# A change to a kernel

A Trainium2 kernel in raw Bass. Each change is traced through the code before it is run; then its result is given, and at the end why.

## The inputs

From the reference program:

~~~python
D_MODEL = 1024
BATCH = 1
SEQ = 256
DEPTH = 2
EPS = 1e-6
SB_HEADS = 8
SB_HEAD_DIM = D_MODEL // 16
SB_WIDTH = SB_HEADS * SB_HEAD_DIM
SB_BLOCK = 128
GLA_HEADS = 4
GLA_DV = D_MODEL // 8
GLA_DK = GLA_DV // 2
GLA_KW = GLA_HEADS * GLA_DK
GLA_VW = GLA_HEADS * GLA_DV
GLA_GATE_RANK = 16
GLA_GATE_NORM = 16.0
GLA_CHUNK = 64
AB_SPLITS = [SB_WIDTH, 2 * SB_WIDTH, 3 * SB_WIDTH,
             3 * SB_WIDTH + GLA_KW, 3 * SB_WIDTH + 2 * GLA_KW,
             3 * SB_WIDTH + 2 * GLA_KW + GLA_VW,
             3 * SB_WIDTH + 2 * GLA_KW + 2 * GLA_VW]
AB_IN = 3 * SB_WIDTH + 2 * GLA_KW + 2 * GLA_VW + GLA_GATE_RANK
AB_MIX = SB_WIDTH + GLA_VW
SGU_WIDTH = 2 * D_MODEL
SGU_GROUPS = 8
SGU_GROUP_DIM = SGU_WIDTH // SGU_GROUPS
SGU_CHUNK = 128
PEER_HEADS = 8
PEER_TOPK = 16
N_KEYS = 128
N_EXPERTS = N_KEYS * N_KEYS
PEER_QDIM = 256
PEER_QHALF = PEER_QDIM // 2
PEER_TOKEN_BLOCK = 128
kernel_name = "hybrid_sb_gla_sgu_peer"
_drawn_inputs = setup_inputs
def setup_inputs(seed: int = 0) -> dict:
    key = jax.random.key(seed)
    ks = jax.random.split(key, 20)
    n_even = (DEPTH + 1) // 2
    n_odd = DEPTH // 2
    nrm = jax.random.normal
    f32 = jnp.float32
    return {
        "x": nrm(ks[0], (BATCH, SEQ, D_MODEL), f32),
        "norm_mix": 1.0 + 0.02 * nrm(ks[1], (DEPTH, D_MODEL), f32),
        "norm_ffn": 1.0 + 0.02 * nrm(ks[2], (DEPTH, D_MODEL), f32),
        "ab_w_in": nrm(ks[3], (n_even, D_MODEL, AB_IN), f32) * D_MODEL ** -0.5,
        "ab_w_alpha2": nrm(ks[4], (n_even, GLA_GATE_RANK, GLA_KW), f32) * GLA_GATE_RANK ** -0.5,
        "ab_b_alpha2": 0.1 * nrm(ks[5], (n_even, GLA_KW), f32),
        "ab_gla_norm": 1.0 + 0.02 * nrm(ks[6], (n_even, GLA_VW), f32),
        "ab_w_out": nrm(ks[7], (n_even, AB_MIX, D_MODEL), f32) * AB_MIX ** -0.5,
        "c_w_in": nrm(ks[8], (n_odd, D_MODEL, 2 * SGU_WIDTH), f32) * D_MODEL ** -0.5,
        "c_v_norm": 1.0 + 0.02 * nrm(ks[9], (n_odd, SGU_WIDTH), f32),
        "c_w_spatial": nrm(ks[10], (n_odd, SGU_GROUPS, SGU_CHUNK, SGU_CHUNK), f32) * SGU_CHUNK ** -0.5,
        "c_b_spatial": 1.0 + 0.02 * nrm(ks[11], (n_odd, SGU_GROUPS, SGU_CHUNK), f32),
        "c_w_out": nrm(ks[12], (n_odd, SGU_WIDTH, D_MODEL), f32) * SGU_WIDTH ** -0.5,
        "peer_w_q": nrm(ks[13], (DEPTH, D_MODEL, PEER_HEADS * PEER_QDIM), f32) * D_MODEL ** -0.5,
        "peer_subkeys": nrm(ks[14], (DEPTH, PEER_HEADS, 2, N_KEYS, PEER_QHALF), f32) * PEER_QHALF ** -0.5,
        "peer_u": nrm(ks[15], (DEPTH, N_EXPERTS, D_MODEL), f32) * D_MODEL ** -0.5,
        "peer_v": nrm(ks[16], (DEPTH, N_EXPERTS, D_MODEL), f32) * PEER_HEADS ** -0.5,
        "final_norm": 1.0 + 0.02 * nrm(ks[17], (D_MODEL,), f32),
    }
def setup_inputs(seed=0):
    import zlib
    import numpy as np
    out = dict(_drawn_inputs(seed))
    spreads = {}
    factors = {}
    for name, (base, spread) in spreads.items():
        noise = np.random.default_rng([zlib.crc32(name.encode()), seed]).standard_normal(out[name].shape)
        drawn = base * np.exp(spread * noise) if base else spread * noise
        out[name] = __import__('jax').numpy.asarray(drawn.astype(out[name].dtype))
    for name, factor in factors.items():
        out[name] = (out[name] * factor).astype(out[name].dtype)
    return out
~~~

## The kernel

This version passes the check below. Parts that the changes do not touch are left out, as marked.

~~~python
import concourse.bass as bass
from concourse import mybir
from collections import namedtuple
from contextlib import ExitStack
P = 128
NBLK = 2
T = P * NBLK
D = 1024
KT = D // P
CH = 512
EPS = 1e-6
SBH, SBD = 8, 64
GH, GDK, GDV, GC = 4, 64, 128, 64
RANK = 16
GATE_NORM = 16.0
SGW, SGG, SGC = 2048, 8, 256
PH, TOPK, NK = 8, 16, 128
NE = PH * TOPK
NEG = -1.0e30
LOWEST = -3.0e38
SLOTS = 10
STEPS = NE
PARTS = 4
PHEADS = PH // PARTS
PQ = 2 * PHEADS
WB = 4
BATCHES = 6
N_CONSTS = 2
N_MASKS = 14
IDENT_MASKS = 2
MIX_COLS, GLA_COLS, ALPHA_COLS, BIAS_COLS = 0, 2 * KT, 2 * KT + GH, 2 * KT + GH + 2
GAIN_COLS = BIAS_COLS + SGG
VNORM_COLS = GAIN_COLS + 3 * KT
N_COLS = VNORM_COLS + SGW // P
LAST_COL = 11
VNORM_COL = 14
def banks_of(kind, args):
    return {"TRANSPOSE": lambda: 2 * len(args[0]), "PROJQK": lambda: 4, "PROJV": lambda: NBLK,
            "RANK": lambda: 1, "ALPHA": lambda: 1, "GQ": lambda: 1, "GK": lambda: 1, "GG": lambda: 1, "GV": lambda: 1,
            "KD": lambda: 2, "GS": lambda: NBLK, "KV": lambda: 2 if args[0] == 0 else 1, "SOUT": lambda: 1,
            "GLAREAD": lambda: 1, "GLAT": lambda: 1,
            "VEC": lambda: 2, "VVEC": lambda: 2,
            "QPROD": lambda: 1, "QDOT": lambda: 1,
            "ZPROJ": lambda: 1, "MIXG": lambda: 1, "MIXT": lambda: 1, "MIXO": lambda: 1,
            }.get(kind, lambda: 0)()
TAKES = {"HTAKE": "TRANSPOSE", "STAKE": "SOUT", "GLATAKE": "GLAT", "QTAKE": "QPROD", "DTAKE": "QDOT", "QMORE": "QPROD", "ZMORE": "ZPROJ", "OMORE": "MIXO",
         "ZTAKE": "ZPROJ", "GTAKE": "MIXG", "TTAKE": "MIXT", "OTAKE": "MIXO"}
PIECES_OF = {"QMORE": 4, "ZMORE": 2, "OMORE": 2}
def first_chunk_holds(layer, m):
    return layer == 0 and m == 0
def chunks_of(kind, args):
    if kind == "QPROD":
        layer, b, m, heads = args
        return int(layer == 1 or (b == 0 and not first_chunk_holds(layer, m)))
    if kind in ("GG", "GV"):
        return int(kind == "GG" and args[0] == 0)
    return {"PROJQK": 2, "PROJV": 1, "GQ": 1, "WOUT": 2, "ZPROJ": 1, "MIXO": 2}.get(kind, 0)
def in_batch(i):
    if i < 2:
        return [(hd, 0, 0) for hd in range(4 * i, 4 * i + 4)]
    return [(hd, kb, 1) for hd in (2 * i - 4, 2 * i - 3) for kb in range(NBLK)]
STICK_BANK = (0, 1, 2, 3, 0, 1)
GAINS = ("ffn0", "ffn1", "final")
ALL = tuple(range(PHEADS))
TILES = 2 * PHEADS
Z_PIECES = 4
O_PIECES = 8
Z_ORDER = ((4, 5, 6, 7, 0, 1, 2, 3), (3, 2, 4, 5, 6, 7, 0, 1))
LOW_ROOMS = ((0, 1), (2, 3))
SCORES_ROOM, Z_HIGH_ROOM, Z_LOW_ROOM = 4, 5, 6
N_ROOMS = 7
TK_PARTS = 6
def gather_with(layer, b, *schedules):
    behind = {}
    for step, stage in (entry for schedule in schedules for entry in schedule):
        behind.setdefault(step, []).append(stage)
    out, at = [("ACC", layer, b)], 0
    for step in range(STEPS):
        if step in behind or step + 1 == STEPS:
            out.append(("GATHER", layer, b, at, step + 1))
            out += behind.get(step, [])
            at = step + 1
    return out
def transposed(norm, *blocks):
    return [("TRANSPOSE", blocks, norm), ("HTAKE", blocks, norm)]
def scored(layer, b, m, heads):
    q = (layer, b, m, heads)
    return [("QPROD", *q)] + [("QMORE", *q, i) for i in range(1, 2 * len(heads))] + [("QTAKE", *q), ("QDOT", *q)]
def projected(at, layer, b, m, gap=2):
    q = (layer, b, m, ALL)
    steps = [int(at + gap * i) for i in range(TILES)]
    done = steps[-1] + 1
    return ([(steps[0], ("QPROD", *q))] + [(steps[i], ("QMORE", *q, i)) for i in range(1, TILES)]
            + [(done, ("QTAKE", *q)), (done + 1, ("QDOT", *q)), (done + 3, ("DTAKE", *q))])
def ranked_now(layer, b, hd):
    out = [("TOPK", layer, b, hd, part) for part in range(TK_PARTS)]
    return out[:4] + [("GEXP", layer, b, hd)] + out[4:]
def ranked(at, layer, b, hd, gap=1):
    out = [(at + gap * part, ("TOPK", layer, b, hd, part)) for part in range(TK_PARTS)]
    return out[:4] + [(at + gap * 4, ("GEXP", layer, b, hd))] + out[4:]
def normed(at, name, b):
    vec = [(at + 1, ("VEC", name, b))] if name in GAINS else []
    return [(at, ("NORM", name, (b,)))] + vec + [(at + 1, ("NMEAN", name, b)), (at + 2, ("NSCALE", name, b))]
def normed_now(name, *blocks):
    return [("NORM", name, blocks)] + [(part, name, b) for b in blocks for part in ("NMEAN", "NSCALE")]
def mixed(at, b, k):
    return [(at, ("MIXG", b, k)), (at + 2, ("GTAKE", b, k)), (at + 3, ("MIXT", b, k)), (at + 5, ("TTAKE", b, k))]
def trunk_for(b, gap, order, between={}):
    out = [(0, ("QKEYS", 1))] if b == 0 else []
    out += [(1, ("ADD", 0, b))] + normed(2, "mix1", b) + [(5, ("TRANSPOSE", (b,), "mix1")), (6, ("HTAKE", (b,), "mix1"))]
    at = 7
    for j in order:
        steps = [int(at + gap * q) for q in range(Z_PIECES)]
        out += [(steps[0], ("ZPROJ", b, j))] + [(steps[q], ("ZMORE", b, j, q)) for q in range(1, Z_PIECES)]
        end = steps[-1]
        at += gap * Z_PIECES
        out += [(end + 1, ("ZTAKE", b, j))]
        if j == 7:
            out += [(end + 2, ("VNORM", b)), (int(at), ("VVEC", b, 0)), (end + 4, ("VMEAN", b)), (end + 5, ("VSCALE", b, 0))]
        elif j < 4:
            if j == 0:
                out += [(int(at), ("VVEC", b, 1)), (int(at) + 1, ("VSCALE", b, 1))]
            if order[0] == 4:
                out += mixed(end, b, j)
            elif j == 0:
                for i, k in enumerate((2, 3, 0)):
                    out += mixed(int(at) + 2 + 2 * i, b, k)
            elif j == 1:
                out += mixed(end + 1, b, j)
        if j in between:
            out += projected(at, 1, *between[j], gap)
            at += gap * TILES
    for n in range(2):
        steps = [int(at + gap * q) for q in range(O_PIECES)]
        out += [(steps[0], ("MIXO", b, n))] + [(steps[q], ("OMORE", b, n, q)) for q in range(1, O_PIECES)]
        at += gap * O_PIECES
        out += [(steps[-1] + 2, ("OTAKE", b, n))]
    at = steps[-1] + 2
    out += normed(at + 1, "ffn1", b) + [(at + 4, ("TRANSPOSE", (b,), "ffn1")), (at + 5, ("HTAKE", (b,), "ffn1"))]
    return sorted(out + projected(at + 5, 1, b, 0, 1.5) + ranked(at + 14, 1, b, 0), key=lambda entry: entry[0])
def ranks_for(b):
    return (ranked(0, 1, b, 1) + projected(1, 1, b, 1, 1.5) + ranked(12, 1, b, 2, 2) + ranked(25, 1, b, 3, 2)
            + ranked(39, 1, b, 4, 2) + ranked(52, 1, b, 5, 2) + ranked(68, 1, b, 6, 2) + ranked(83, 1, b, 7, 2))
def parts_for(b):
    return ranks_for(b) + projected(25, 1, b, 2) + projected(53, 1, b, 3)
def parts_of_layer0():
    out = [(0, ("SOUT", 1)), (1, ("STAKE", 1)), (1, ("GLASTAT", 1)), (2, ("GLAMEAN", 1)), (3, ("GLAOUT", 1)),
           (4, ("GLAT", 1)), (5, ("GLATAKE", 1)), (6, ("SPATIAL",)), (20, ("CAUSAL",))]
    out += [(step, ("OUT", 1, n, q)) for n, steps in enumerate(((2, 3, 6, 7), (4, 5, 8, 9))) for q, step in enumerate(steps)]
    out += ranked(0, 0, 0, 1) + [(10, ("OADD", 1))] + normed(11, "ffn0", 1)
    out += [(15, ("TRANSPOSE", (1,), "ffn0")), (16, ("HTAKE", (1,), "ffn0"))]
    return (out + projected(12, 0, 0, 1, 1) + ranked(20, 0, 0, 2) + projected(17, 0, 1, 1, 3) + ranked(26, 0, 0, 3)
            + projected(27, 0, 0, 2) + projected(35, 0, 1, 2, 4) + ranked(38, 0, 0, 4, 2) + projected(39, 0, 0, 3)
            + ranked(49, 0, 0, 5, 2) + projected(49, 0, 1, 3, 4) + ranked(61, 0, 0, 6, 2) + projected(65, 0, 1, 0, 4)
            + ranked(73, 0, 0, 7, 2) + ranked(85, 0, 1, 0, 2) + ranked(97, 0, 1, 1, 2) + ranked(109, 0, 1, 2, 2)
            + ranked(121, 0, 1, 3))
def rest_of_layer0():
    return ranked(4, 0, 1, 4, 2) + ranked(18, 0, 1, 5, 2) + ranked(32, 0, 1, 6, 2) + ranked(46, 0, 1, 7, 2)
PLAN = ([("COLS",)] + normed_now("mix0", 0) + normed_now("mix0", 1) + transposed("mix0", 0, 1)
        + [("PROJQK",), ("STICKZ", 0), ("STICKZ", 1), ("SOFT", 0), ("SOFTLN", 0), ("LOG", 0), ("SOFT", 1), ("SOFTLN", 1),
           ("LOG", 1), ("PROJV",), ("RANK",), ("QKEYS", 0), ("STICKE", 0), ("ALPHA",), ("STICKE", 1), ("GQ",), ("GK",),
           ("GG", 0), ("KD",), ("GG", 1), ("GS",), ("GV", 0), ("WOUT",), ("SOUT", 0), ("STAKE", 0), ("KV", 0),
           ("OUT", 0, 0, 0), ("OUT", 0, 0, 1), ("GLAREAD", 0), ("OUT", 0, 1, 0), ("OUT", 0, 1, 1),
           ("GLASTAT", 0), ("GLAMEAN", 0), ("GLAOUT", 0), ("GLAT", 0), ("GLATAKE", 0), ("OUT", 0, 0, 2), ("OUT", 0, 0, 3), ("OUT", 0, 1, 2), ("OUT", 0, 1, 3),
           ("VEC", "ffn0", 0), ("STICKZ", 2), ("STICKZ", 3), ("OADD", 0), *normed_now("ffn0", 0),
           ("TRANSPOSE", (0,), "ffn0"), ("HTAKE", (0,), "ffn0")]
        + scored(0, 0, 0, (0,)) + [("DTAKE", 0, 0, 0, (0,)), ("STICKZ", 4), ("STICKZ", 5), ("SOFT", 2, 3, 4, 5)]
        + ranked_now(0, 0, 0)
        + [("SOFTLN", 2, 3, 4, 5), ("GV", 1), ("LOG", 2, 3, 4, 5)] + scored(0, 0, 0, (1,))[:-1]
        + [("STICKE", 2), ("STICKE", 3), ("KV", 1), ("QDOT", 0, 0, 0, (1,)), ("DTAKE", 0, 0, 0, (1,)),
           ("STICKE", 4), ("STICKE", 5), ("GLAREAD", 1)]
        + gather_with(0, 0, parts_of_layer0())
        + gather_with(0, 1, trunk_for(0, 1.9, Z_ORDER[0]), rest_of_layer0())
        + gather_with(1, 0, ranks_for(0), trunk_for(1, 1.6, Z_ORDER[1], {4: (0, 2), 0: (0, 3)}))
        + gather_with(1, 1, [(1, ("ADD", 1, 0))], parts_for(1), normed(14, "final", 0) + [(16, ("STORE", 0))])
        + [("FINISH",)])
IDS_ORDER = {stage[1:]: k for k, stage in enumerate(s for s in PLAN if s[0] == "GEXP")}
Place = namedtuple("Place", "bank chunk x_writes banks")
def walk():
    bank = chunk = x_writes = 0
    banks, chunks = {}, {}
    for kind, *args in PLAN:
        first = (TAKES[kind], *args[:PIECES_OF.get(kind, len(args))]) if kind in TAKES else (kind, *args)
        banks[kind, *args] = banks[first] if kind in TAKES else bank
        if first == (kind, *args):
            shared = kind == "QPROD" and args[0] == 0 and args[1] == 1 and args[2] > 0
            chunks[first] = chunks["QPROD", 0, 0, *args[2:]] if shared else chunk
        yield kind, args, Place(banks[kind, *args], chunks.get(first, chunk), x_writes, banks)
        bank += banks_of(kind, args)
        chunk += chunks_of(kind, args)
        x_writes += kind in ("ADD", "OADD") or (kind == "OTAKE" and args[1] == 1)
def half_uses(kind, args, places):
    if kind == "ZPROJ":
        return (places["ZMORE", *args, 1], places["ZMORE", *args, 3])
    if kind == "MIXO":
        return tuple(places["OMORE", *args, q] for q in (1, 3, 5, 7))
    if kind == "QPROD":
        last = (0, 1, *args[2:]) if args[0] == 0 else args
        done = places["QMORE", *last, TILES - 1] if len(args[3]) == PHEADS else places["QTAKE", *args]
        return (done, done)
    return None
def weight_rooms():
    places = {stage: at for at, stage in enumerate(PLAN)}
    last_mix = [max(places["MIXT", b, k] for k in range(4)) for b in range(NBLK)]
    spans = {SCORES_ROOM: [(places["TOPK", 0, 1, PH - 1, TK_PARTS - 1], places["VEC", "final", 0])]}
    for room in (Z_HIGH_ROOM, Z_LOW_ROOM):
        spans[room] = [(last_mix[0], places["ZTAKE", 1, Z_ORDER[1][0]]), (last_mix[1], len(PLAN))]
    kept = {("ZPROJ", 1, 3): ("ZPROJ", 0, 3), ("ZPROJ", 1, 2): ("ZPROJ", 0, 2), ("QPROD", 1, 1, 3, ALL): ("QPROD", 1, 0, 3, ALL)}
    kept_halves = {("ZPROJ", 0, 3): (0, 1), ("ZPROJ", 0, 2): (0,), ("QPROD", 1, 0, 3, ALL): (0, 1)}
    used_until, fills, pinned, homes = [-1] * N_ROOMS, [0] * N_ROOMS, set(), {}
    rooms, numbers, fresh = [], [], []
    for kind, args, at in walk():
        for i in range(chunks_of(kind, args)):
            name, n = (kind, *args), len(rooms)
            uses = half_uses(kind, args, places)
            place, number, new = [], [], []
            for half in range(2):
                if uses is None:
                    room, wait = 2 * (n % 2) + half, "used"
                    used_until[room] = places["OUT", 1, i, 3] if kind == "WOUT" else places[name]
                elif name in kept and half in kept_halves[kept[name]]:
                    room, wait = homes[kept[name]][half], None
                    pinned.discard(room)
                    used_until[room] = uses[half]
                else:
                    begin, end = places[name], uses[2 * i + half]
                    if kind == "MIXO" and i:
                        begin = places["OMORE", *args, 4]
                    choice = []
                    for r in range(N_ROOMS):
                        free_from, ok = used_until[r], r < SCORES_ROOM
                        for a, z in spans.get(r, ()):
                            if a < begin and end < z:
                                free_from, ok = max(free_from, a), True
                        if ok and free_from < begin and r not in pinned:
                            choice.append((free_from, r))
                    forced = name == ("ZPROJ", 0, 2) and half == 0
                    free_from, room = max(choice, key=lambda c: c[1]) if forced else min(choice)
                    wait = "used" if used_until[room] == free_from else "span"
                    used_until[room] = end
                if wait:
                    fills[room] += 1
                place.append(room)
                number.append(fills[room])
                new.append(wait)
                if half in kept_halves.get(name, ()):
                    pinned.add(room)
            rooms.append(place)
            numbers.append(number)
            fresh.append(new)
            homes[name] = place
    return rooms, numbers, fresh
ROOMS, FILLS, LOADS = weight_rooms()
HALVES = {}
for _stage in PLAN:
    if (_stage[0] == "ZMORE" and _stage[3] == 1) or (_stage[0] == "OMORE" and _stage[3] in (1, 3, 5)):
        HALVES[_stage] = len(HALVES) + 1
BANKS = {}
QUERIES = {}
for _kind, _args, _at in walk():
    BANKS[_kind, *_args] = _at.bank
    if _kind == "QPROD":
        QUERIES[*_args,] = len(QUERIES) % 3
def trunk(nc, x_in, cols, ab_w_in, ab_w_rank, ab_w_alpha2, ab_w_out, c_w_in, c_spatial, c_w_out,
          peer_w_q, peer_keys, peer_uv, out):
    f32, i32, u32 = mybir.dt.float32, mybir.dt.int32, mybir.dt.uint32
    ALU = mybir.AluOpType
    ACT = mybir.ActivationFunctionType
    AX = mybir.AxisListType
    ctx = ExitStack()
    with ctx:
        def sb(name, shape, dt=f32):
            return ctx.enter_context(nc.sbuf_tensor(name, shape, dt))
        def sem(name):
            return ctx.enter_context(nc.semaphore(name))
        x = sb("x", [P, NBLK, D])
        h = sb("h", [P, NBLK, D])
        hT = sb("hT", [P, KT, T])
        mixT = sb("mixT", [P, KT, T])
        weights = sb("weights", [P, 2, KT, CH])
        ring = sb("ring", [P, SLOTS, 2 * D])
        z = sb("z", [P, 2 * SGW])
        scores = sb("scores", [P, 2 * PH * NK])
        scores1 = sb("scores1", [P, 2 * PH * NK])
        stick_masks = sb("stick_masks", [P, 4, P])
        last_decay = sb("last_decay", [P, 2])
        consts = sb("consts", [P, N_COLS])
        keysT = sb("keysT", [P, 2 * PH, NK])
        spatialT = sb("spatialT", [P, SGG, P])
        queries = sb("queries", [P, 3, CH])
        diag = sb("diag", [P, SLOTS, P])
        ident = sb("ident", [P, P])
        digits = sb("digits", [P, TOPK])
        w_alpha = sb("w_alpha", [RANK, GH * GDK])
        w_rank = sb("w_rank", [P, KT, RANK])
        squares = sb("squares", [P, 16])
        roots = sb("roots", [P, 2, 16])
        scale = sb("scale", [P, 16])
        gla_stat = sb("gla_stat", [P, NBLK, 3, GH])
        alphaT = sb("alphaT", [RANK, T])
        top = sb("top", [P, 2, TOPK])
        topi = sb("topi", [P, 2, TOPK], u32)
        topf = sb("topf", [P, 2, TOPK])
# ... lines 304 to 313 left out
        acc = [ctx.enter_context(nc.psum_tensor(f"acc{k}", [P, CH], f32)) for k in range(4)]
        work = [ctx.enter_context(nc.psum_tensor(f"work{k}", [P, CH], f32)) for k in range(WB)]
        def slots(k, n=1):
            return ring[:, :, :].rearrange("p a b -> p (a b)")[:, k * D:(k + n) * D]
# ... lines 318 to 320 left out
        suffix = stick_masks[:, 0:2, :]
        before = stick_masks[:, 2, :]
        beyond = stick_masks[:, 3, :]
        gain_cols = consts[:, MIX_COLS:MIX_COLS + 2 * KT]
        gla_cols = consts[:, GLA_COLS:GLA_COLS + GH]
        b_alpha = consts[:, ALPHA_COLS:ALPHA_COLS + 2]
        b_spatial = consts[:, BIAS_COLS:BIAS_COLS + SGG]
        gain_final = scores1[:, 0:D]
        prob0 = slots(0).rearrange("p (j t) -> p j t", t=P)
        kin = slots(1)[:, 0:2 * T].rearrange("p (j t) -> p j t", t=T)
        kdz = slots(2)[:, 0:768].rearrange("p (c j t) -> p c j t", c=3, j=2)
        resets = slots(2)[:, 768:768 + T]
        gv_chunk = slots(4, 4).rearrange("p (k n) -> p k n", n=CH)
        kz = slots(8, 2).rearrange("p (j t) -> p j t", t=T)
        qT = slots(10).rearrange("p (j t) -> p j t", t=T)
        kd = slots(17)[:, 0:768].rearrange("p (c j t) -> p c j t", c=3, j=2)
        v_g = [slots(k)[:, 0:CH] for k in (3, 19)]
        gg = [slots(3)[:, CH:2 * CH], h[:, 1, CH:2 * CH]]
        prob1 = scores1[:, :].rearrange("p (j k t) -> p j k t", k=NBLK, t=P)
        v_sb = spatialT[:, :, :].rearrange("p a b -> p (a b)").rearrange("p (b n) -> p b n", b=NBLK)
        qz = slots(14).rearrange("p (j t) -> p j t", t=T)
        state = slots(15)[:, 0:768].rearrange("p (c j t) -> p c j t", c=3, j=2)
        scT = slots(16).rearrange("p (b j t) -> p b j t", b=NBLK, j=GH)
        og = [slots(18)[:, 0:CH], h[:, 1, 0:CH]]
        za, t1, la, bc = (scores[:, k * CH:(k + 1) * CH] for k in range(4))
        eb, enb, edec = (z[:, k * CH:(k + 1) * CH] for k in range(3))
        stick = [z[:, 1536 + i * CH:1536 + (i + 1) * CH] for i in range(2)] + [slots(12, 2)[:, i * CH:(i + 1) * CH] for i in range(4)]
        mixT1 = mixT[:, :, :].rearrange("p a b -> p (a b)").rearrange("p (k t) -> p k t", t=P)
        full = [sem(f"bank_full{k}") for k in range(WB)]
        free = [sem(f"bank_free{k}") for k in range(WB)]
        chunk_in = [sem(f"chunk_in{k}") for k in range(N_ROOMS)]
        half_used = sem("half_used")
        first_chunk_in = sem("first_chunk_in")
        out_full = sem("out_full")
        x_in_sem = [sem(f"x_in{b}") for b in range(NBLK)]
        consts_in = sem("consts_in")
        cols_in = sem("cols_in")
        gain_kept = sem("gain_kept")
        spatial_in = sem("spatial_in")
        keys_in = sem("keys_in")
        masks = sem("masks")
        spatial_masked = sem("spatial_masked")
        x_ready = sem("x_ready")
        sq_ready = sem("sq_ready")
        mean_ready = sem("mean_ready")
        root_ready = sem("root_ready")
        h_ready = sem("h_ready")
        act_link = sem("act_link")
        dve_link = sem("dve_link")
        act_out = sem("act_out")
        dve_out = sem("dve_out")
        experts_ready = sem("experts_ready")
        gates_ready = sem("gates_ready")
        gla_in = sem("gla_in")
        scores_masked = sem("scores_masked")
        gla_states = sem("gla_states")
        scores_full = sem("scores_full")
        soft_ready = sem("soft_ready")
        sums_full = sem("sums_full")
        gv_chunk_in = sem("gv_chunk_in")
        log_ready = sem("log_ready")
        exp_ready = sem("exp_ready")
        prob_ready = sem("prob_ready")
        v_ready = sem("v_ready")
        row_in = [sem(f"row_in{k}") for k in range(SLOTS)]
        dots_done = sem("dots_done")
        gate_shifted = sem("gate_shifted")
        gate_exp = sem("gate_exp")
        diag_ready = sem("diag_ready")
        rows_used = sem("rows_used")
        stored = sem("stored")
        first_half_full = sem("first_half_full")
        last_scale = sem("last_scale")
        def await_bank(eng, n):
            eng.wait_ge(full[n % WB], n // WB + 1)
            return work[n % WB]
        def claim_bank(eng, n):
            if n >= WB:
                eng.wait_ge(free[n % WB], n // WB)
            return work[n % WB]
        def await_chunk(eng, n, halves=(0, 1)):
            for half in halves:
                eng.wait_ge(chunk_in[ROOMS[n][half]], 16 * FILLS[n][half])
            return [wide_rooms[ROOMS[n][k // 4]][:, k % 4, :] for k in range(KT)]
        def first_step(layer, b):
            return (2 * layer + b) * STEPS
        def score_rows(layer, b):
            return scores1[:, :] if (layer, b) == (0, 1) else scores[:, :]
        def head_of(tile, b, hd):
            return tile[:, b, hd * TOPK:(hd + 1) * TOPK]
        def halves(bank, n=2):
            return bank[:, :].rearrange("p (j t) -> p j t", j=n)
        uv_rows = peer_uv.rearrange("l e d -> (l e) d")
        block = ctx.enter_context(nc.Block())
        @block.sync
        def _(sp):
            norms = 0
            room_used = {}
            def filled(n):
                return full[n % WB], n // WB + 1
            def load_chunk(n, src, used, block=0):
                for half in range(2):
                    room = ROOMS[n][half]
                    if LOADS[n][half] == "span" and room == SCORES_ROOM:
                        sp.wait_ge(experts_ready, 1 + IDS_ORDER[0, 1, PH - 1])
                    elif LOADS[n][half] == "span":
                        sp.wait_ge(*filled(max(BANKS["MIXT", block, k] for k in range(4))))
                    elif LOADS[n][half] and room in room_used:
                        sp.wait_ge(*room_used[room])
                    if LOADS[n][half]:
                        sp.dma_start(wide_rooms[room], src[:, 4 * half:4 * half + 4, :]).then_inc(chunk_in[room], 16)
                    room_used[room] = used[half]
            for kind, args, at in walk():
                bank, chunk = at.bank, at.chunk
                if kind == "COLS":
                    for b in range(NBLK):
                        sp.dma_start(x[:, b, :], x_in[0, b * P:(b + 1) * P, :]).then_inc(x_in_sem[b], 16)
                    sp.dma_start(consts[:, :], cols).then_inc(cols_in, 16)
                elif kind == "NORM":
                    norms += len(args[1])
                elif kind == "PROJQK":
                    for j in range(2):
                        load_chunk(chunk + j, ab_w_in[j], 2 * [filled(bank + 2 * j + 1)])
                    sp.dma_start(w_rank[:, :, :], ab_w_rank).then_inc(consts_in, 16)
                elif kind == "PROJV":
                    load_chunk(chunk, ab_w_in[2], 2 * [filled(bank + 1)])
                elif kind == "GQ":
                    load_chunk(chunk, ab_w_in[3], 2 * [filled(BANKS["GK",])])
                    for k in range(2):
                        sp.dma_start(gv_chunk[:, k * KT // 2:(k + 1) * KT // 2, :], ab_w_in[4][:, k * KT // 2:(k + 1) * KT // 2, :]).then_inc(gv_chunk_in, 16)
                elif kind == "GG" and args[0] == 0:
                    load_chunk(chunk, ab_w_in[5], 2 * [filled(BANKS["GG", 1])])
                elif kind == "WOUT":
                    for n in range(2):
                        load_chunk(chunk + n, ab_w_out[n], 2 * [(out_full, 3 + n)])
                elif kind == "GLAREAD" and args[0] == 0:
                    sp.wait_ge(*filled(bank))
                    sp.wait_ge(gla_states, 2)
                    sp.wait_ge(prob_ready, 2)
                    sp.dma_start(first_chunk, peer_w_q[0, 0]).then_inc(first_chunk_in, 16)
                elif kind == "SPATIAL":
                    sp.wait_ge(*filled(BANKS["SOUT", 1]))
                    sp.dma_start(spatialT[:, :, :], c_spatial).then_inc(spatial_in, 16)
                elif kind == "QKEYS":
                    if args[0]:
                        sp.wait_ge(*filled(BANKS["QDOT", 0, 1, 0, ALL]))
                    sp.dma_start(keysT[:, :, :], peer_keys[args[0]]).then_inc(keys_in, 16)
                elif kind == "QPROD" and not first_chunk_holds(args[0], args[2]):
                    layer, b, m, heads = args
                    if layer == 1:
                        load_chunk(chunk, peer_w_q[layer, m], 2 * [filled(bank)], b)
                    elif b == 0:
                        load_chunk(chunk, peer_w_q[layer, m], 2 * [filled(BANKS["QPROD", layer, 1, m, heads])])
                elif kind == "ZPROJ":
                    load_chunk(chunk, c_w_in[args[1]], [(half_used, HALVES["ZMORE", *args, 1]), filled(bank)])
                elif kind == "MIXO":
                    b, n = args
                    done = [(half_used, HALVES["OMORE", b, n, q]) for q in (1, 3, 5)] + [filled(bank)]
                    for i in range(2):
                        load_chunk(chunk + i, c_w_out[1 - i if b else i, n], done[2 * i:2 * i + 2], b)
                elif kind == "FINISH":
                    sp.wait_ge(h_ready, norms + 1)
                    sp.dma_start(out[0, (NBLK - 1) * P:, CH:D], h[:, NBLK - 1, CH:D]).then_inc(stored, 16)
                elif kind == "STORE":
                    sp.wait_ge(h_ready, norms)
                    sp.dma_start(out[0, args[0] * P:(args[0] + 1) * P, :], h[:, args[0], :]).then_inc(stored, 16)
            sp.wait_ge(stored, 16 * (NBLK + 1))
        @block.gpsimd
        def _(pool):
            made = [0]
            def after(ins):
                made[0] += 1
                ins.then_inc(masks, 1)
            after(pool.memset(ident[:, :], 0.0))
            pool.wait_ge(masks, 1)
            after(pool.affine_select(out=ident[:, :], in_=ident[:, :], compare_op=ALU.not_equal, fill=1.0,
                                     base=0, pattern=[[-1, P]], channel_multiplier=1))
            assert made[0] == IDENT_MASKS
            for tile, value in ((suffix, -1.0), (before, 1.0), (beyond, 0.0), (resets, 1.0)):
                after(pool.memset(tile, value))
            for tile in (kz, qz, kdz):
                after(pool.memset(tile, 0.0))
            pool.wait_ge(masks, made[0])
            after(pool.affine_select(out=suffix[:, 0, :], in_=suffix[:, 0, :], compare_op=ALU.is_ge, fill=0.0,
                                     base=0, pattern=[[-1, P]], channel_multiplier=1))
            after(pool.affine_select(out=before, in_=before, compare_op=ALU.is_gt, fill=0.0, base=0,
                                     pattern=[[1, P]], channel_multiplier=-1))
            after(pool.affine_select(out=beyond, in_=beyond, compare_op=ALU.is_gt, fill=NEG, base=0,
                                     pattern=[[1, P]], channel_multiplier=-1))
            after(pool.affine_select(out=resets[:, :].rearrange("p (c t) -> p c t", t=GC),
                                     in_=resets[:, :].rearrange("p (c t) -> p c t", t=GC),
                                     compare_op=ALU.not_equal, fill=0.0, base=0,
                                     pattern=[[0, T // GC], [1, GC]], channel_multiplier=0))
            after(pool.iota(digits[:, :], pattern=[[1, TOPK]], base=0, channel_multiplier=0,
                            allow_small_or_imprecise_dtypes=True))
            assert made[0] == N_MASKS
            for kind, args, at in walk():
                bank, chunk = at.bank, at.chunk
                if kind == "CAUSAL":
                    pool.wait_ge(spatial_in, 16)
                    pool.affine_select(out=spatialT[:, :, :], in_=spatialT[:, :, :], compare_op=ALU.is_ge, fill=0.0, base=0,
                                       pattern=[[0, SGG], [1, P]], channel_multiplier=-1).then_inc(spatial_masked, 1)
                elif kind == "GS":
                    for b in range(NBLK):
                        n = bank + b
                        pool.wait_ge(free[n % WB], n // WB + 1)
                        pool.affine_select(out=scT[:, b], in_=scT[:, b], compare_op=ALU.is_ge, fill=0.0, base=0,
                                           pattern=[[0, GH], [1, P]], channel_multiplier=-1).then_inc(scores_masked, 1)
                        pool.wait_ge(scores_masked, 2 * b + 1)
                        pool.memset(scT[0:GC, b, :, GC:P], 0.0).then_inc(scores_masked, 1)
                elif kind == "GATHER":
                    layer, b, i0, i1 = args
                    for step in range(i0, i1):
                        t = first_step(layer, b) + step
                        pool.wait_ge(experts_ready, 1 + IDS_ORDER[layer, b, step // TOPK])
                        if t == 2:
                            n = BANKS["GV", 1]
                            pool.wait_ge(full[n % WB], n // WB + 1)
                        elif t == 4:
                            pool.wait_ge(scores_full, BATCHES)
                        elif t == 6:
                            pool.wait_ge(sums_full, BATCHES)
                        elif t == 7:
                            n = BANKS["GLAREAD", 1]
                            pool.wait_ge(full[n % WB], n // WB + 1)
                        if t >= SLOTS:
                            pool.wait_ge(rows_used, t - SLOTS + 1)
                        pool.indirect_dma_start(
                            ring[:, t % SLOTS, :], None, uv_rows,
                            bass.IndirectOffsetOnAxis(ap=experts[:, b, step:step + 1], axis=0))\
                            .then_inc(row_in[t % SLOTS], 16)
        @block.scalar
        def _(act):
            links = [0]
            seen = {"dve": 0, "norm": 0, "root": 0}
            def link(ins):
                links[0] += 1
                ins.then_inc(act_link, 1)
                act.wait_ge(act_link, links[0])
            def await_dve():
                seen["dve"] += 1
                act.wait_ge(dve_out, seen["dve"])
            def norm(b, x_writes):
                k = seen["norm"]
                seen["norm"] += 1
                if k < NBLK:
                    act.wait_ge(x_in_sem[b], 16)
                else:
                    act.wait_ge(x_ready, x_writes)
                nc.scalar.activation(h[:, b, :], x[:, b, :], ACT.Square,
                                     accum_out=squares[:, k:k + 1]).then_inc(sq_ready, 1)
            def norm_root():
                k = seen["root"]
                seen["root"] += 1
                act.wait_ge(mean_ready, k + 1)
                nc.scalar.activation(roots[:, 1, k:k + 1], roots[:, 0, k:k + 1], ACT.Sqrt).then_inc(root_ready, 1)
            def take_hT(n, b):
                for half in range(2):
                    w = await_bank(act, n + half)
                    nc.scalar.activation(hT[:, half * 4:half * 4 + 4, b * P:(b + 1) * P], halves(w, 4), ACT.Copy)\
                        .then_inc(free[(n + half) % WB], 1)
            act.dma_start(w_alpha[:, :], ab_w_alpha2).then_inc(consts_in, 16)
            def stick_soft(batches):
                for i in batches:
                    act.wait_ge(scores_full, i + 1)
                    last = nc.scalar.activation(stick[i], acc[STICK_BANK[i]][:, :], ACT.Abs)
                link(last)
                for i in batches:
                    last = nc.scalar.activation(stick[i], stick[i], ACT.Exp, scale=-1.0)
                link(last)
            def stick_ln(batches):
                for i in batches:
                    nc.scalar.activation(stick[i], stick[i], ACT.Ln, bias=1.0).then_inc(soft_ready, 1)
            def stick_prob(i):
                act.wait_ge(exp_ready, i + 1)
                w = acc[STICK_BANK[i]]
                if i < 2:
                    dst = prob0[:, 4 * i:4 * i + 4, :].rearrange("p j t -> p (j t)")
                else:
                    dst = prob1[:, 2 * i - 4:2 * i - 2].rearrange("p j k t -> p (j k t)")
                nc.scalar.activation(dst, w[:, :], ACT.Exp).then_inc(prob_ready, 1)
            for kind, args, at in walk():
                bank, chunk = at.bank, at.chunk
                if kind == "COLS":
                    act.wait_ge(masks, IDENT_MASKS)
                    nc.scalar.activation(roots[:, 1, VNORM_COL - 1:VNORM_COL], ident[:, 0:1], ACT.Sqrt)
                elif kind == "PROJQK":
                    for j in range(2):
                        w = await_bank(act, bank + j)
                        nc.scalar.activation(qT[:, 2 * j:2 * j + 2, :], halves(w), ACT.Copy, scale=SBD ** -0.5)\
                            .then_inc(free[(bank + j) % WB], 1)
# ... lines 612 to 751 left out
        def _(dve):
# ... lines 753 to 755 left out
            def link(ins):
                links[0] += 1
                ins.then_inc(dve_link, 1)
                dve.wait_ge(dve_link, links[0])
            def await_act():
                seen["act"] += 1
                dve.wait_ge(act_out, seen["act"])
            def norm_mean():
                k = seen["norm"]
                seen["norm"] += 1
                dve.wait_ge(sq_ready, k + 1)
                nc.vector.tensor_scalar(roots[:, 0, k:k + 1], squares[:, k:k + 1], 1.0 / D, EPS, ALU.mult, ALU.add)\
                    .then_inc(mean_ready, 1)
            def norm_scale(b, name):
# ... lines 770 to 779 left out
                else:
                    n = BANKS["VEC", name, b]
                    for half in range(2):
                        w = await_bank(dve, n + half)
# ... lines 784 to 791 left out
            def take_keys(n0):
                dve.wait_ge(masks, N_MASKS)
                w = halves(await_bank(dve, n0))
                for j in range(2):
                    for r in range(2):
                        rows = slice(64 * r, 64 * r + 64)
                        last = nc.vector.tensor_copy(kz[rows, 2 * j + r, :], w[rows, j, :])
                last.then_inc(free[n0 % WB], 1)
# ... lines 800 to 811 left out
            def gla_take(n, dst):
                w = await_bank(dve, n)
                link(nc.vector.tensor_copy(dst, w[:, :]))
                dve.sem_inc(free[n % WB], 1)
            def gla_silu(n, b):
                await_act()
                link(nc.vector.tensor_tensor(gg[b], gg[b], work[n % WB][:, :], ALU.mult))
                dve.sem_inc(free[n % WB], 1)
# ... lines 820 to 850 left out
            def gla_mean(b):
                await_act()
                nc.vector.tensor_scalar(gla_stat[:, b, 1, :], gla_stat[:, b, 0, :], 1.0 / GDV, EPS, ALU.mult, ALU.add)\
                    .then_inc(dve_out, 1)
            def gla_norm(n, b):
                await_act()
                link(nc.vector.reciprocal(gla_stat[:, b, 1, :], gla_stat[:, b, 2, :]))
                w = work[n % WB]
                for hd in range(GH):
                    cols = slice(hd * GDV, (hd + 1) * GDV)
                    last = nc.vector.scalar_tensor_tensor(og[b][:, cols], w[:, cols], gla_stat[:, b, 1, hd:hd + 1],
                                                          gg[b][:, cols], ALU.mult, ALU.mult)
                last.then_inc(free[n % WB], 1)
            def stick_log(i):
                dve.wait_ge(soft_ready, i + 1)
                w, s = acc[STICK_BANK[i]], stick[i]
                shape = [P, 4, P] if i < 2 else [P, 2, P]
                own = s.rearrange("p (j t) -> p j t", t=P) if i < 2 else s.rearrange("p (j k t) -> p j k t", k=2, t=P)[:, :, 1, :]
                last = nc.vector.scalar_tensor_tensor(s, w[:, :], 0.0, s, ALU.max, ALU.add)
                link(last)
                nc.vector.tensor_tensor(own, own, before.unsqueeze(1).to_broadcast(shape), ALU.mult).then_inc(log_ready, 1)
            def stick_mask(i):
                dve.wait_ge(sums_full, i + 1)
                w = acc[STICK_BANK[i]]
                shape = [P, 4, P] if i < 2 else [P, 2, P]
                own = halves(w, 4) if i < 2 else w[:, :].rearrange("p (j k t) -> p j k t", k=2, t=P)[:, :, 1, :]
                nc.vector.tensor_tensor(own, own, beyond.unsqueeze(1).to_broadcast(shape), ALU.add).then_inc(exp_ready, 1)
            def top_first(values, out_v, out_i, rows):
                for k in range(rows):
                    last = nc.vector.max(out_v[:, k, 0:8], values[:, k, :])
                link(last)
                for k in range(rows):
                    nc.vector.max_index(out_i[:, k, 0:8], out_v[:, k, 0:8], values[:, k, :])
                for k in range(rows):
                    last = nc.vector.match_replace(values[:, k, :], out_v[:, k, 0:8], values[:, k, :], LOWEST)
                link(last)
            def top_second(values, out_v, out_i, rows):
                for k in range(rows):
                    last = nc.vector.max(out_v[:, k, 8:16], values[:, k, :])
                link(last)
                for k in range(rows):
                    last = nc.vector.max_index(out_i[:, k, 8:16], out_v[:, k, 8:16], values[:, k, :])
                link(last)
            def pair_sums(rows):
                shape = [P, TOPK, TOPK]
                link(nc.vector.tensor_tensor(rows.rearrange("p (a c) -> p a c", a=TOPK),
                                             top[:, 0, :].unsqueeze(2).to_broadcast(shape),
                                             top[:, 1, :].unsqueeze(1).to_broadcast(shape), ALU.add))
            def ranks():
                nc.vector.tensor_scalar(digit[:, 0, :], where[:, :], 4, None, ALU.logical_shift_right)
                nc.vector.tensor_scalar(digit[:, 1, :], where[:, :], 15, None, ALU.bitwise_and)
                link(nc.vector.tensor_copy(topf[:, :, :], topi[:, :, :]))
                link(nc.vector.tensor_copy(digitf[:, :, :], digit[:, :, :]))
            def pick(rows, q):
                hot = rows.rearrange("p (n a) -> p n a", a=TOPK)
                shape = [P, TOPK, TOPK]
                link(nc.vector.tensor_tensor(hot, digitf[:, q, :].unsqueeze(2).to_broadcast(shape),
                                             digits[:, :].unsqueeze(1).to_broadcast(shape), ALU.is_equal))
                link(nc.vector.tensor_tensor(hot, hot, topf[:, q, :].unsqueeze(1).to_broadcast(shape), ALU.mult))
                link(nc.vector.tensor_reduce(picked[:, q, :], hot, AX.X, ALU.add))
            def expert_ids(layer, b, hd):
                link(nc.vector.tensor_scalar(picked[:, 0, :], picked[:, 0, :], float(NK), float(layer * NK * NK),
                                             ALU.mult, ALU.add))
                nc.vector.tensor_tensor(head_of(experts, b, hd), picked[:, 0, :], picked[:, 1, :], ALU.add)\
                    .then_inc(experts_ready, 1)
            def gate_shift(b, hd):
                nc.vector.tensor_tensor(head_of(gates, b, hd), best[:, :], best[:, 0:1].to_broadcast([P, TOPK]),
                                        ALU.subtract).then_inc(gate_shifted, 1)
            def gate_norm(layer, b, hd):
                g = head_of(gates, b, hd)
                dve.wait_ge(gate_exp, 1 + IDS_ORDER[layer, b, hd])
                link(nc.vector.tensor_reduce(gsum[:, 0:1], g, AX.X, ALU.add))
                link(nc.vector.reciprocal(gsum[:, 1:2], gsum[:, 0:1]))
                link(nc.vector.tensor_tensor(g, g, gsum[:, 1:2].to_broadcast([P, TOPK]), ALU.mult))
            for kind, args, at in walk():
# ... lines 926 to 1039 left out
                elif kind == "VSCALE":
                    b, half = args
                    k = VNORM_COL + b
                    if half == 0:
                        await_act()
                        link(nc.vector.reciprocal(scale[:, k:k + 1], roots[:, 1, k:k + 1]))
                    n = BANKS["VVEC", b, half]
                    for i in range(2):
                        w = await_bank(dve, n + i)
# ... lines 1049 to 1074 left out
        def _(pe):
            seen = {"norm": 0}
            def transpose(dst, src):
                return nc.tensor.matmul(dst, src, ident[:, :], is_transpose=True, start=True, stop=True)
            def make_hT(n, b):
                seen["norm"] += 1
                pe.wait_ge(h_ready, seen["norm"])
                for half in range(2):
                    w = claim_bank(pe, n + half)
                    for c in range(4):
                        k = half * 4 + c
                        last = transpose(w[:, c * P:(c + 1) * P], h[:, b, k * P:(k + 1) * P])
                    last.then_inc(full[(n + half) % WB], 1)
            def fill_transposed(n, src):
                w = claim_bank(pe, n)
                for c in range(4):
                    last = transpose(w[:, c * P:(c + 1) * P], src[:, c * P:(c + 1) * P])
                last.then_inc(full[n % WB], 1)
            def spread(n0, col):
                pe.wait_ge(cols_in, 16)
                for n in range(2):
                    w = claim_bank(pe, n0 + n)
                    for i in range(4):
                        at = col + 4 * n + i
                        last = nc.tensor.matmul(w[:, i * P:(i + 1) * P], consts[:, at:at + 1].to_broadcast([P, P]),
                                                ident[:, :], start=True, stop=True)
                    last.then_inc(full[(n0 + n) % WB], 1)
            def own_copies(n, count):
                for k in range(n, n + count):
                    pe.wait_ge(free[k % WB], k // WB + 1)
# ... lines 1105 to 1140 left out
            def sgu_out(n, chunk, b, q=0):
                i = q * 2 // O_PIECES
                kh = 1 - i if b else i
                for k in (2 * kh, 2 * kh + 1):
                    own_copies(BANKS["MIXT", b, k], 1)
                each = 2 * KT // O_PIECES
                wt = await_chunk(pe, chunk + i, (each * q % KT // 4,))
# ... lines 1148 to 1155 left out
            def gate_input(n):
                w = claim_bank(pe, n)
                pe.wait_ge(consts_in, 16 * N_CONSTS)
                for k in range(KT):
                    last = nc.tensor.matmul(w[0:RANK, 0:T], w_rank[:, k, :], hT[:, k, :], start=(k == 0), stop=(k == KT - 1))
                last.then_inc(full[n % WB], 1)
            def gate_logits(n):
                w = claim_bank(pe, n)
                for j in range(2):
                    last = nc.tensor.matmul(w[:, j * T:(j + 1) * T], w_alpha[:, j * P:(j + 1) * P], alphaT[:, :],
                                            start=True, stop=True)
                last.then_inc(full[n % WB], 1)
            def gla_keys(n0):
                pe.wait_ge(gla_in, 1)
                for k in range(2):
                    w = claim_bank(pe, n0 + k)
                    pairs = [(c, j) for c in ((0, 1) if k == 0 else (2,)) for j in range(2)]
                    for at, (c, j) in enumerate(pairs):
                        last = transpose(w[:, at * P:(at + 1) * P], kdz[:, c, j, :])
                    last.then_inc(full[(n0 + k) % WB], 1)
            def gla_sums(n0, chunks):
                for n, c in enumerate(chunks, n0):
                    w = claim_bank(pe, n)
                    for j in range(2):
                        last = nc.tensor.matmul(w[:, j * T:(j + 1) * T], kd[:, c, j, :],
                                                v_g[c // 2][:, j * T:(j + 1) * T], start=True, stop=True)
                    last.then_inc(full[n % WB], 1)
            def gla_scores(n0):
                for b in range(NBLK):
                    w = claim_bank(pe, n0 + b)
                    for hd in range(GH):
                        last = nc.tensor.matmul(w[:, hd * P:(hd + 1) * P], kin[:, hd // 2, b * P:(b + 1) * P],
                                                qz[:, hd, b * P:(b + 1) * P], start=True, stop=True)
                    last.then_inc(full[(n0 + b) % WB], 1)
            def gla_values(n, b):
                w = claim_bank(pe, n)
                for k in range(KT):
                    if k % (KT // 2) == 0:
                        pe.wait_ge(gv_chunk_in, 16 * (2 * k // KT + 1))
                    last = nc.tensor.matmul(w[:, :], hT[:, k, b * P:(b + 1) * P], gv_chunk[:, k, :],
                                            start=(k == 0), stop=(k == KT - 1))
                last.then_inc(full[n % WB], 1)
# ... lines 1198 to 1244 left out
            for kind, args, at in walk():
# ... lines 1246 to 1275 left out
                elif kind == "KV":
                    own_copies(at.banks["KD",], 2)
                    own_copies(BANKS["GV", args[0]], 1)
                    gla_sums(bank, (0, 1) if args[0] == 0 else (2,))
                elif kind == "SOUT":
# ... lines 1281 to 1283 left out
                elif kind == "GLAREAD":
                    own_copies(BANKS["GV", args[0]], 1)
                    gla_out(bank, args[0])
                elif kind == "GLAT":
# ... lines 1288 to 1290 left out
                elif kind == "OUT":
                    b, n, q = args
                    own_copies(BANKS["GLAT" if q >= 2 else "SOUT", b], 1)
                    wt = await_chunk(pe, at.chunk - 2 + n, (q // 2,))
                    for k in range(q * KT // 4, (q + 1) * KT // 4):
# ... lines 1296 to 1306 left out
                elif kind == "QMORE":
                    query_tile(bank, chunk, *args)
                elif kind == "QDOT":
                    layer, b, m, heads = args
                    pe.wait_ge(keys_in, 16 * (layer + 1))
                    own_copies(BANKS["QPROD", *args], 1)
                    w = claim_bank(pe, bank)
                    for t in range(2 * len(heads)):
# ... lines 1315 to 1364 left out
def kernel(**inputs):
# ... lines 1366 to 1369 left out
    def chunks(w):
        k, n = w.shape
        return w.reshape(k // D, KT, P, n // CH, CH).transpose(0, 3, 2, 1, 4)
# ... lines 1373 to 1393 left out
    for name, a in laid.items():
        a = _np.ascontiguousarray(a)
        arrays[f"in_{name}"] = a
        args.append(nc.dram_tensor(f"in_{name}", a.shape, _mybir.dt.from_np(a.dtype), kind="ExternalInput").ap())
    out = nc.dram_tensor("out", (1, T, D), _mybir.dt.float32, kind="ExternalOutput").ap()
# ... lines 1399 to 1402 left out
~~~

## The check

Each version is built for the chip and then run in the instruction-level simulator with its race detector on. The run must end, and the outputs must be finite and agree with the reference within bounds. A version can fail by a data race, a semaphore race, a deadlock, NaN or inf, wrong values, a read of memory that it has not written, or a refusal by the build. The simulator fills memory that was never written with NaN and refuses most reads of bytes that still belong to an earlier tile. The race detector takes semaphore waits and drains, with what follows from them, as order. Queue order serves between TensorE's matmuls and transposes, except in the row-tile case below; on another engine it does not order a compute instruction's write after an earlier compute instruction's read, whatever the distance. It also counts as data races, when nothing orders them, two engines on one PSUM bank and 32-partition quadrant, reads included; two matmuls from different row tiles of one tiling mode into one bank and quadrant; and two Pool instructions in which different Q7 cores both read or both write the same 16 partitions, the cores being counted from each operand's start partition. A wait on an engine's compute instruction covers its earlier compute instructions. Most reads of SBUF or PSUM bytes last written under another tensor's name are refused, padding included.

## Change 1, to the kernel above

~~~diff
--- before.py
+++ after.py
@@ -149,13 +149,14 @@
     out += [(step, ("OUT", 1, n, q)) for n, steps in enumerate(((2, 3, 6, 7), (4, 5, 8, 9))) for q, step in enumerate(steps)]
     out += ranked(0, 0, 0, 1) + [(10, ("OADD", 1))] + normed(11, "ffn0", 1)
     out += [(15, ("TRANSPOSE", (1,), "ffn0")), (16, ("HTAKE", (1,), "ffn0"))]
-    return (out + projected(12, 0, 0, 1, 1) + ranked(20, 0, 0, 2) + projected(17, 0, 1, 1, 3) + ranked(26, 0, 0, 3)
-            + projected(27, 0, 0, 2) + projected(35, 0, 1, 2, 4) + ranked(38, 0, 0, 4, 2) + projected(39, 0, 0, 3)
-            + ranked(49, 0, 0, 5, 2) + projected(49, 0, 1, 3, 4) + ranked(61, 0, 0, 6, 2) + projected(65, 0, 1, 0, 4)
-            + ranked(73, 0, 0, 7, 2) + ranked(85, 0, 1, 0, 2) + ranked(97, 0, 1, 1, 2) + ranked(109, 0, 1, 2, 2)
-            + ranked(121, 0, 1, 3))
+    return (out + projected(12, 0, 0, 1, 1) + ranked(20, 0, 0, 2) + ranked(26, 0, 0, 3)
+            + projected(27, 0, 0, 2) + ranked(38, 0, 0, 4, 2) + projected(38, 0, 1, 1, 5) + ranked(50, 0, 0, 5, 2)
+            + projected(56, 0, 1, 2, 3) + projected(68, 0, 0, 3, 1.5) + ranked(77, 0, 0, 6) + projected(76, 0, 1, 0, 4)
+            + ranked(85, 0, 0, 7, 2) + projected(91, 0, 1, 3, 4) + ranked(97, 0, 1, 0, 2) + ranked(108, 0, 1, 1, 2)
+            + ranked(120, 0, 1, 2))
 def rest_of_layer0():
-    return ranked(4, 0, 1, 4, 2) + ranked(18, 0, 1, 5, 2) + ranked(32, 0, 1, 6, 2) + ranked(46, 0, 1, 7, 2)
+    return (ranked(2, 0, 1, 3, 2) + ranked(14, 0, 1, 4, 2) + ranked(26, 0, 1, 5, 2) + ranked(37, 0, 1, 6, 2)
+            + ranked(48, 0, 1, 7, 2))
 PLAN = ([("COLS",)] + normed_now("mix0", 0) + normed_now("mix0", 1) + transposed("mix0", 0, 1)
         + [("PROJQK",), ("STICKZ", 0), ("STICKZ", 1), ("SOFT", 0), ("SOFTLN", 0), ("LOG", 0), ("SOFT", 1), ("SOFTLN", 1),
            ("LOG", 1), ("PROJV",), ("RANK",), ("QKEYS", 0), ("STICKE", 0), ("ALPHA",), ("STICKE", 1), ("GQ",), ("GK",),
~~~

### Trace

1. The diff, in order.
- Hunk 1, `parts_of_layer0`: moves the QPROD/QMORE/QTAKE/QDOT/DTAKE groups of (0,1,1), (0,1,2), (0,0,3), (0,1,0), (0,1,3) and heads 5, 6, 7 of block 0 and 0, 1, 2 of block 1. Touched: work banks and their `full`/`free` counts, `queries` slots, weight rooms, `keysT`, `scores`, `scores1`, `IDS_ORDER`.
- Same hunk, `rest_of_layer0`: head 3 of block 1 moves into the second gather at 2; heads 4 to 7 start at 14, 26, 37, 48. Touched: `experts`, `gates`, `experts_ready` order, the span of `SCORES_ROOM`.

2. Does any stage fall past step 127 and vanish in `gather_with`? `ranked(120, 0, 1, 2)` has layer 0, b 1, hd 2 and default gap 1, so its parts are at 120 to 125. `ranked(108, 0, 1, 1, 2)` spans 108 to 118, and `ranked(97, 0, 1, 0, 2)` spans 97 to 107. The rest run 2–12, 14–24, 26–36, 37–47, 48–58. None is lost. The call signature `ranked(at, layer, b, hd, gap=1)` closes it.

3. Do two rankings overlap in `top`, `topi`, `picked`? Block 0: 0–5, 20–25, 26–31, 38–48, 50–60, 77–82, 85–95. Then 97–107, 108–118, 120–125. They are disjoint, so the GEXP order equals the order of the expert lists, and `IDS_ORDER` counts (0,0,0..7) as 0..7 and (0,1,0..7) as 8..15.

4. Are scores there before each ranking? `projected` puts QTAKE one step after the last tile, QDOT two after, DTAKE four after.
- (0,0,1): tiles 12–15, DTAKE 19, head 2 at 20.
- (0,0,2): 27, 29, 31, 33, DTAKE 37, head 4 at 38.
- (0,1,1): 38, 43, 48, 53, QDOT 55, DTAKE 57; head 2 of block 1 at 120.
- (0,1,2): 56, 59, 62, 65, QDOT 67, DTAKE 69.
- (0,0,3): gap 1.5 gives 68, 69, 71, 72, QDOT 74, DTAKE 76; head 6 at 77.
- (0,1,0): 76, 80, 84, 88, QDOT 90, DTAKE 92; head 0 at 97.
- (0,1,3): 91, 95, 99, 103, QDOT 105, DTAKE 107; its heads are ranked in the second gather.
Every ranking follows its DTAKE.

5. Can the gathers deadlock on late ids? Pool waits for head hd at step 16·hd. Block 0: head 5 is needed at 80 and ready at 60; head 6 at 96, ready at 82; head 7 at 112, ready at 95. Block 1: head 3 is needed at 48 and ready at 12; head 5 at 80, ready at 36; head 7 at 112, ready at 58. The ids always precede the row step in the plan, so no cycle appears here.

6. Do the work banks wrap onto a tile still open? Step 12 has VEC first (n, n+1), then QPROD (0,0,1) on n+2, TRANSPOSE at 15 on n+3 and n+4, QTAKE at 16, QDOT at 17 on n+5. The next claim of bank n+6 is the QPROD at 27, after that QTAKE. From 38 to 54 QPROD (0,1,1) stays open with no other claim. Afterwards QPROD and QDOT alternate, one bank each. `claim_bank` waits `free[n % WB]` at `n // WB`, which earlier stages satisfy.

7. Are the weight rooms still safe? `half_uses` ends a layer 0 chunk at QMORE (0,1,m,ALL,3): m=1 lives 12 to 53, m=2 27 to 65, m=3 68 to 103. At 27 two of the rooms 0–3 are held by m=1 and two are open; at 68 all four are open and `min(choice)` gives m=3 those of m=1. The SP wait is `filled(BANKS["QPROD", layer, 1, m, heads])` for m=1, the true last reader. `chunks["QPROD", 0, 0, *args[2:]]` exists in time: 12 before 38, 27 before 56, 68 before 91. The end of head 7's ranking moves from 56 to 58; block 0's Z chunks begin at 7, 14, 22, 29, 37, 45, 52, 60, so none begins between them. Closed.

8. Who else depended on the old order of the projections? `keysT` is one buffer for both layers. SP reloads it at `("QKEYS", 1)`, the first stage in step 0 of the second gather, under
`sp.wait_ge(*filled(BANKS["QDOT", 0, 1, 0, ALL]))`.
Before the change, (0,1,3) had tiles 49, 53, 57, 61 and QDOT 63, while (0,1,0) had tiles 65, 69, 73, 77 and QDOT 79. QDOT (0,1,0) was the last layer 0 reader, so the wait covered all of them. Now QDOT (0,1,0) is at 90 and QDOT (0,1,3) at 105.

9. Does the wait reach the later QDOT through numbers? Let QDOT (0,1,0) own bank number n. QPROD (0,1,3) takes n+1 at 91 and QDOT (0,1,3) takes n+2 at 105. The awaited semaphore is `full[n % 4]` at n//4 + 1, incremented by the first QDOT. Bank n+2 has a different `full` semaphore, and QDOT (0,1,3) comes after the awaited QDOT in PE's program, so nothing about it is implied.

10. Does another SP wait order the reload? SP's previous plan work is the load of the (0,0,3) chunk at 68, which waits on QPROD (0,1,1). SP has no GATHER, TOPK, QDOT or DTAKE branch. ZPROJ loads come after QKEYS in SP's program. So SP goes from the room wait straight to the `full[n % 4]` wait and then issues `sp.dma_start(keysT[:, :, :], peer_keys[args[0]])`.

11. Could the PE side supply the order? The QDOT waits `keys_in` at 16·(layer+1) = 16, satisfied by the first key load. It does not wait for 32, and an order after the second DMA would be wrong anyway. The left-out body of QDOT reads the keys for its matmuls; that read is implied by the `keys_in` wait and by this SP guard. The Trainium skill's DMA page makes semaphores the ordering tool, and none here links QDOT (0,1,3)'s read to the DMA write. The reload can fire some fourteen steps before that read, so layer 1 keys may also score layer 0's last two heads of block 1.

12. Remaining place: `queries` rotates over three. A QTAKE waits for its own QPROD's full bank, and PE issues that QPROD after the QDOT three queries back: QPROD (0,1,3) at 91 follows QDOT (0,1,2) at 67. No fault is added.

13. Weighing: rankings, gathers, banks and rooms hold. The `keysT` reload against QDOT (0,1,3) is unordered on every schedule, a DMA write against TensorE reads. Wrong values would be its consequence, met later. The forecast is a data race.

Verdict before the run: it fails with a data race (chance of passing: 3 in 100).

### Result

The version failed with a data race.

~~~text
RaceCondition: Single-core race (core 0)
READ(keysT) without proper synchronization with prior op WRITE(keysT) that updates keys_in to 32, but this READ only waited on keys_in >= 16. The prior op is SDMA packets on HWDGE queue of SP (qSPDynamicHW) engines 0,1,2,3,4,5,6,7,8,9,10,11,12,13,14,15 (#29 on engine 0).
Prior Instruction I-102 :  SP DMACopy wait:S[bank_full2]>=14 out=[dt.float32@keysT_set:[[2048, 128], [1, 2048]]] in=[dt.float32@in_peer_keys_set+262144:[[2048, 128], [1, 2048]]] queue=qSPDynamicHW mode=Copy oob_is_err=True cce_op=AluOpType.bypass single_packet=False ant_dge_precooked=True  update:S[keys_in]+=16
Current Instruction I-10556 :  PE Matmult wait:S[bank_free0]>=14 out=[dt.float32@work0_set:[[512, 128], [1, 128]]] in=[dt.float32@keysT_set+1536:[[2048, 128], [1, 128]], dt.float32@queries_set+1024:[[1536, 128], [1, 128]]] start_tensor_calc=True stop_tensor_calc=True tile_size=(128, 128) tile_position=(0, 0) 
~~~

## Trying a fix

Steps 8 to 11 found it. Prior I-102 waits bank_full2 >= 14, bank 54, QDOT (0,1,0); current I-10556 claims work0 with bank_free0 >= 14, bank 56, and reads keysT+1536, part 3. The reload must await the highest-numbered layer 0 QDOT of block 1.

~~~diff
--- before.py
+++ after.py
@@ -465,5 +465,5 @@
                 elif kind == "QKEYS":
                     if args[0]:
-                        sp.wait_ge(*filled(BANKS["QDOT", 0, 1, 0, ALL]))
+                        sp.wait_ge(*filled(max(BANKS["QDOT", 0, 1, m, ALL] for m in range(PARTS))))
                     sp.dma_start(keysT[:, :, :], peer_keys[args[0]]).then_inc(keys_in, 16)
                 elif kind == "QPROD" and not first_chunk_holds(args[0], args[2]):
~~~

The maximum picks bank 56, so SP waits bank_full0 >= 15, raised by QDOT (0,1,3); a wait on PE covers its earlier key reads, block 0's included. That QDOT precedes the reload in the plan and needs only the first keys and chunks already issued, so no cycle arises. Layer 1 still waits for keys_in 32. What remains is a fault in left-out lines that the first race hid, which seems unlikely. Chance of passing: 90 in 100.

The patched version passed the check.

The run confirms the cure: the awaited bank now follows the order of block 1's QDOTs, and the check passes, though not on a chip. A block 0 QDOT planned after them would still not be awaited; here the last one is at 74. That a QDOT raises its bank's `full` rests on left-out lines. The reload, which could start after QDOT (0,1,0), now starts after the last layer 0 reader, so it no longer overlaps the TensorE work from the one to the other. The forecast's "needs only the first keys and chunks already issued" is too narrow: QDOT also waits at `own_copies` and `claim_bank`. The pass shows no other place that the checker would have mended.

## Why change 1 failed

The message reports a read and a reload of `keysT` with no order between them. A buffer may be refilled only when its last reader is ordered before the refill, here by SP's wait. Before the change, QDOT (0,1,0) was that reader, so the old wait sufficed. TensorE matmuls complete in program order, as the Trainium skill's TensorE page states, so the last QDOT's `full` covers the earlier ones. A chip could be harmed: layer 1 keys could land first and score heads 6 and 7 of block 1 wrongly (not run).

The trace in hindsight. The forecast was right, by the real cause. Steps 8 and 9 decided it: the order of the two QDOTs swaps, and the later one fills a bank that the wait does not name. Step 11's "some fourteen steps before that read" should be 15, from 90 to 105. Step 6's claim that earlier stages satisfy the `free` waits, step 9's that QDOT increments its bank's `full` and step 12's "A QTAKE waits for its own QPROD's full bank" rest on left-out lines. The patched version keeps the new schedule, so its pass settles, for the checker, the doubts about rankings, weight rooms, banks and `queries`. The wrong values of step 13 were not run. No second fault showed.

To carry over. When stages of a static plan are reordered, look up every wait that names one fixed stage as the last reader of a reloaded buffer, and recount whether that stage is still the last.
